# A change to a kernel

A Trainium2 kernel in Tile. Each change is traced through the code before it is run; then its result is given, and at the end why.

## The inputs

From the reference program:

~~~python
D_MODEL = 1024
BATCH = 1
SEQ = 256
DEPTH = 2
PLE_DIM = 256
D_FF = 2752
M_HEADS = 4
M_HEAD_DIM = 256
M_WIDTH = M_HEADS * M_HEAD_DIM
M_CHUNK = 64
CONV_K = 4
A_Q_HEADS = 16
A_KV_HEADS = 4
A_HEAD_DIM = 64
A_GROUP = A_Q_HEADS // A_KV_HEADS
A_WIDTH = A_Q_HEADS * A_HEAD_DIM
A_KV_WIDTH = A_KV_HEADS * A_HEAD_DIM
WINDOW = 128
A_BLOCK = 128
EPS = 1e-6
N_IN = 4 * M_WIDTH + 2 * M_HEADS + A_WIDTH + 2 * A_KV_WIDTH + 2 * D_MODEL
D_MIX = D_MODEL
A_DIM = D_MIX // 4
A_GROUPS = 4
A_CHUNK = 128
B_HEAD_DIM = 128
B_DIM = D_MIX // 2
B_HEADS = B_DIM // B_HEAD_DIM
B_CONV = 4
B_CHUNK = 64
C_HEAD_DIM = 64
C_DIM = D_MIX - A_DIM - B_DIM
C_HEADS = C_DIM // C_HEAD_DIM
C_CONFIGS = ((128, 1), (512, 4), (2048, 16))
C_QBLOCK = 128
ROPE_THETA = 10000.0
IN_SIZES = (A_DIM, A_DIM, 3 * B_DIM, B_DIM, B_HEADS, B_HEADS, C_DIM, C_DIM, C_DIM)
D_IN = sum(IN_SIZES)
D_FF_2 = ((8 * D_MODEL // 3 + 127) // 128) * 128
N_EXPERTS = 8
TOP_K = 2
N_DENSE = (DEPTH + 1) // 2
def setup_inputs(seed=0):
    out = dict(first_inputs(seed))
    for name, value in second_inputs(seed + 1).items():
        if name != "x":
            out[name + "_2"] = value
    return out
def setup_inputs(seed=0):
    import zlib
    import numpy as np
    out = dict(_drawn_inputs(seed))
    spreads = {}
    factors = {'ffn1_norm': 2.697,
     'm_conv_b': 8.0,
     'm_igate_b': 46.714,
     'm_out_norm': 3.387,
     'a_q_norm': 8.0,
     'a_k_norm': 6.312,
     'a_sinks': 31.293,
     'ple_norm': 4.234,
     'a_ln_g_2': 26.464,
     'a_ln_b_2': 25.271,
     'a_bs_2': 22.019,
     'b_norm_g_2': 7.558}
    for name, (base, spread) in spreads.items():
        noise = np.random.default_rng([zlib.crc32(name.encode()), seed]).standard_normal(out[name].shape)
        drawn = base * np.exp(spread * noise) if base else spread * noise
        out[name] = __import__('jax').numpy.asarray(drawn.astype(out[name].dtype))
    for name, factor in factors.items():
        out[name] = (out[name] * factor).astype(out[name].dtype)
    return out
~~~

## The kernel

This version passes the check below. Parts that the changes do not touch are left out, as marked.

~~~python
from contextlib import ExitStack
import ml_dtypes
import numpy as np
import concourse.bass as bass
import concourse.tile as tile
from concourse import mybir
F32 = mybir.dt.float32
F32R = mybir.dt.float32r
BF16 = mybir.dt.bfloat16
I32 = mybir.dt.int32
AF = mybir.ActivationFunctionType
ALU = mybir.AluOpType
AX = mybir.AxisListType
D = 1024
T = 256
KD = D // 128
DEPTH = 2
FF1 = 2752
FF2 = 2816
EPS = 1e-6
NPIECE = 39
NROW = 6
NRAW = 4
NSPLIT = 6
LAG = 2
MIX1 = "vtvtotot"
def n_tiles(n):
    out, c = [], 0
    while n - c >= 1024 or n - c in (512, 768):
        out.append((c, 512))
        c += 512
    r = n - c
    if r > 512:
        a = (r // 2 + 127) // 128 * 128
        out += [(c, a), (c + a, r - a)]
    elif r:
        out.append((c, r))
    return out
def k_tiles(k):
    return [(c, min(128, k - c)) for c in range(0, k, 128)]
def group(s):
    return 4 if s > 256 else 8
def lay_cols(w, tiles=None):
    k, n = w.shape
    parts = []
    for c, s in tiles or n_tiles(n):
        gr = group(s)
        for g in range(0, k // 128, gr):
            m = min(gr, k // 128 - g)
            b = w[g * 128:(g + m) * 128, c:c + s].reshape(m, 128, s)
            parts.append(b.transpose(1, 0, 2).reshape(-1))
    return np.concatenate(parts)
def lay_rows(w):
    k, n = w.shape
    parts = []
    kt = k_tiles(k)
    for i in range(0, len(kt), 2):
        pair = kt[i:i + 2]
        if len(pair) == 2 and pair[1][1] == 128:
            b = w[pair[0][0]:pair[0][0] + 256].reshape(2, 128, n).transpose(1, 0, 2)
            parts.append(b.reshape(-1))
        else:
            for c, s in pair:
                parts.append(w[c:c + s].reshape(-1))
    return np.concatenate(parts)
class FT:
    def __init__(self, K, name, wide=False):
        self.K, self.name, self.wide, self.p = K, name, wide, {}
    def piece(self, i, b, t):
        key = (i, b // 2) if self.wide else (i, b // 4, t)
        if key not in self.p:
            for j in range(2):
                self.p[(j,) + key[1:]] = self.K.piece([128, 2, T] if self.wide else [128, 4, 128], F32R, self.name)
        return self.p[key]
    def blocks(self, i, b, m, t, w=128):
        p = self.piece(i, b, t)
        if self.wide:
            return p[:w, b % 2:b % 2 + m, t * 128:(t + 1) * 128]
        return p[:w, b % 4:b % 4 + m]
    def per(self):
        return 2 if self.wide else 4
    def stat(self, b, t, w=128):
        return tuple(self.blocks(i, b, 1, t, w).rearrange("p k t -> p (k t)") for i in range(2))
    def mov(self, b):
        return tuple(self.piece(i, b, 0)[:, b % 2] for i in range(2))
class Kernel:
    def __init__(self, tc, A, ctx):
        self.tc, self.nc, self.A = tc, tc.nc, A
        nc = self.nc
        pool = lambda name, bufs=1, **k: ctx.enter_context(tc.tile_pool(name=name, bufs=bufs, **k))
        self.cst = pool("cst")
        self.wp = pool("wp")
        self.sm = pool("sm")
        self.act = pool("act")
        self.pm = pool("pm", space=bass.MemoryType.PSUM)
        self.h = self.cst.tile([128, 2, D], F32, name="h")
        self.clock, self.tasks, self.count, self.depth = 0.0, [], 0, 0
    def spawn(self, gen, delay=0.0):
        self.count += 1
        t = [self.clock + delay, self.count, gen, False]
        self.tasks.append(t)
        return t
    def advance(self, t):
        self.depth += 1
        try:
            t[0] = self.clock + next(t[2])
        except StopIteration:
            t[3] = True
            self.tasks.remove(t)
        self.depth -= 1
    def step(self):
        while True:
            ready = [t for t in self.tasks if t[0] <= self.clock]
            if not ready:
                return
            self.advance(min(ready, key=lambda t: t[1]))
    def join(self, *ts):
        while not all(t[3] for t in ts):
            self.step()
            rest = [t for t in ts if not t[3]]
            if rest:
                self.clock = max(self.clock, min(t[0] for t in self.tasks))
    def mm(self, out, lhsT, rhs, start=True, stop=True):
        n = 1
        for d in out.shape[1:]:
            n *= d
        self.clock += max(n, 256) / 2400.0 if lhsT.dtype == F32R else max(n, 128) / 600.0
        return self.nc.tensor.matmul(out, lhsT, rhs, start=start, stop=stop)
    def tr(self, out, src):
        self.clock += 0.11
        return self.nc.tensor.transpose(out, src, self.ident)
    def load_consts(self):
        nc = self.nc
        self.ident = self.const("c_ident", 128)
        self.mhalf = self.cst.tile([128, 32], F32, name="mhalf")
        nc.vector.memset(self.mhalf, -0.5)
        warm = self.small([128, 1], "warm")
        nc.scalar.activation(warm, self.mhalf[:, 0:1], AF.Tanh)
    def load_consts_1(self):
        nc = self.nc
        self.identb = self.cst.tile([128, 128], BF16, name="identb")
        nc.vector.tensor_copy(self.identb, self.ident)
        self.le = self.const("c_le", 128)
        self.gt = self.const("c_gt", 128)
        self.band = self.const("c_band", 256, BF16)
        self.neg = self.band[:, 128:]
        self.ones = self.cst.tile([128, 128], F32, name="ones")
        nc.vector.memset(self.ones, 1.0)
        self.kz = [self.cst.tile([128, 2, T], F32, name=f"kz{j}") for j in range(4)]
        for p in self.kz:
            for c in range(2):
                nc.gpsimd.memset(p[64 - 64 * c:128 - 64 * c, c], 0.0)
    def load_consts_2(self):
        self.cos = self.const("c_cos", 128).rearrange("p (t d) -> p t d", t=2)
        self.sin = self.const("c_sin", 128).rearrange("p (t d) -> p t d", t=2)
        self.dmask = self.const("c_dmask", 256, BF16)
        self.dnum = self.const("c_dnum", 256, BF16)
        self.lev = self.const("c_lev", 128, BF16)
        self.levT = self.const("c_levT", 7 * 128, BF16).rearrange("p (l s) -> p l s", s=128)
        self.iota = self.const("c_iota", 256)
        self.before = self.const("c_before", 64, BF16).rearrange("p (e j) -> p e j", j=8)
    def const(self, name, n, dt=F32):
        t = self.cst.tile([128, n], dt, name=name)
        self.nc.scalar.dma_start(t, self.A[name])
        return t
    def piece(self, shape, dt=F32, name="pc"):
        return self.act.tile(shape, dt, tag="pc", name=name, bufs=NPIECE)
    def row(self, shape):
        return self.act.tile(shape, F32, tag="row", name="row", bufs=NROW)
    def t1(self, shape, name="t1", dt=F32):
        return self.act.tile(shape, dt, tag="t1", name=name, bufs=6)
    def small(self, shape, tag, bufs=1, dt=F32):
        return self.sm.tile(shape, dt, tag=tag, name=tag, bufs=bufs)
    def ps(self):
        tag = "pw" if self.depth else "ps"
        return self.pm.tile([128, 512], F32, tag=tag, name=tag, bufs=4)
    def bcast_row(self, src, n, tag=None, eng=None):
        out = []
        for c in range(0, n, 512):
            m = min(512, n - c)
            t = self.row([128, m]) if tag is None else self.small([128, m], tag)
            (eng or self.nc.scalar).dma_start(t, bass.AP(tensor=src.tensor, offset=src.offset + c, ap=[[0, 128], [1, m]]))
            out.append(t)
        return out if tag is None else out[0]
    def chunk(self, src, off, p, m, s):
        nc = self.nc
        f = m * s
        raw = self.wp.tile([128, 2048], F32, tag="raw", name="raw", bufs=NRAW)
        nc.sync.dma_start(raw[:p, :f], bass.AP(tensor=src.tensor, offset=src.offset + off, ap=[[f, p], [1, f]]))
        out = []
        step = max(1, 1024 // s)
        for j in range(0, m, step):
            n = min(step, m - j)
            wh = self.wp.tile([128, 1024], F32R, tag="wh", name="wh", bufs=NSPLIT)
            wl = self.wp.tile([128, 1024], F32R, tag="wl", name="wl", bufs=NSPLIT)
            r = raw[:p, j * s:(j + n) * s]
            nc.scalar.activation(wh[:p, :n * s], r, AF.Copy)
            nc.vector.tensor_tensor(wl[:p, :n * s], r, wh[:p, :n * s].bitcast(F32), op=ALU.subtract)
            out += [(wh[:p, i * s:(i + 1) * s], wl[:p, i * s:(i + 1) * s]) for i in range(n)]
        return out
    def chunks_cols(self, src, off, k, tiles):
        for i, (c, s) in enumerate(tiles):
            gr = group(s)
            for g in range(0, k // 128, gr):
                m = min(gr, k // 128 - g)
                w = self.chunk(src, off, 128, m, s)
                off += 128 * m * s
                yield i, [(g + j,) + w[j] for j in range(m)]
    def chunks_rows(self, src, off, k, n):
        kt = k_tiles(k)
        for i in range(0, len(kt), 2):
            pair = kt[i:i + 2]
            if len(pair) == 2 and pair[1][1] == 128:
                w = self.chunk(src, off, 128, 2, n)
                off += 256 * n
                yield [(i + j, 128) + w[j] for j in range(2)]
            else:
                for j, (c, s) in enumerate(pair):
                    w = self.chunk(src, off, s, 1, n)
                    off += s * n
                    yield [(i + j, s) + w[0]]
    def mm3(self, ps, a, b, start, stop):
        self.mm(ps, a[0], b[0], start, False)
        self.mm(ps, a[0], b[1], False, False)
        self.mm(ps, a[1], b[0], False, stop)
    def rstd(self, out, var):
        n = 1
        for s in out.shape[1:]:
            n *= s
        e = self.mhalf[:, :n]
        if len(out.shape) == 3:
            e = e.rearrange("p (a b) -> p a b", b=out.shape[2])
        self.nc.gpsimd.tensor_tensor(out, var, e, op=ALU.pow)
    def split(self, dst, b0, m, t, ps, last=128):
        nc = self.nc
        b = b0
        while b < b0 + m:
            n = min(dst.per() - b % dst.per(), b0 + m - b)
            w = 128
            if last != 128 and b + n == b0 + m:
                if n > 1:
                    n -= 1
                else:
                    w = last
            hi, lo = dst.blocks(0, b, n, t, w), dst.blocks(1, b, n, t, w)
            p3 = ps[:w, (b - b0) * 128:(b - b0 + n) * 128].rearrange("p (k t) -> p k t", t=128)
            nc.scalar.activation(hi, p3, AF.Copy)
            nc.vector.tensor_tensor(lo, p3, hi.bitcast(F32), op=ALU.subtract)
            b += n
    def to_T(self, src, n, dst, b0, t, last=128):
        ps = self.ps()
        for j in range(n):
            w = last if j == n - 1 else 128
            self.tr(ps[:w, j * 128:(j + 1) * 128], src[:, j * 128:j * 128 + w])
        self.split(dst, b0, n, t, ps, last)
    def norm_prep(self, gain, wide=False, eng=None):
        nc = self.nc
        gb = self.bcast_row(gain, D, eng=eng)
        x = FT(self, "x", wide)
        def chain(t):
            ss = self.small([128, 2], "ss", 4)
            junk = self.piece([128, D], BF16, "junk")
            nc.scalar.activation(junk, self.h[:, t], AF.Square, accum_out=ss[:, 0:1])
            nc.vector.tensor_scalar(ss[:, 0:1], ss[:, 0:1], 1.0 / D, EPS, op0=ALU.mult, op1=ALU.add)
            self.rstd(ss[:, 1:2], ss[:, 0:1])
            xn = []
            for c in range(2):
                xn.append(self.piece([128, 512], F32, "xn"))
                nc.vector.scalar_tensor_tensor(xn[c], self.h[:, t, c * 512:(c + 1) * 512], ss[:, 1:2], gb[c], op0=ALU.mult, op1=ALU.mult)
            yield 1.5
            for c in range(2):
                self.to_T(xn[c], 4, x, 4 * c, t)
                yield 0.0
            yield 1.0
        return self.prep(x, chain)
    def raw_prep(self, wide=False):
        x = FT(self, "x", wide)
        def chain(t):
            yield 1.0
            for c in range(2):
                self.to_T(self.h[:, t, c * 512:(c + 1) * 512], 4, x, 4 * c, t)
                yield 0.0
            yield 1.0
        return self.prep(x, chain)
    def prep(self, x, chain):
        x.chain, x.task = chain, {}
        return x
    def go(self, x, t, delay=0.0):
        if x is not None:
            x.task[t] = self.spawn(x.chain(t), delay)
    def need(self, x, *ts):
        for t in ts:
            if t in getattr(x, "task", {}):
                self.join(x.task[t])
    def stream(self, chunks, n, use):
        pend = []
        for i, ch in enumerate(chunks):
            use(0, ch)
            self.step()
            pend.append(ch)
            while len(pend) > (LAG if i < LAG or i >= n - LAG else 1):
                use(1, pend.pop(0))
                self.step()
        for ch in pend:
            use(1, ch)
            self.step()
    def proj(self, x, src, off, k, tiles, evac):
        nk = k // 128
        ps = {}
        def use(t, c):
            i, ch = c
            s = tiles[i][1]
            self.need(x, t)
            if ch[0][0] == 0:
                ps[i, t] = self.ps()
            for kk, wh, wl in ch:
                self.mm3(ps[i, t][:, :s], x.stat(kk, t), (wh, wl), kk == 0, kk == nk - 1)
            if ch[-1][0] == nk - 1:
                evac(i, t, ps.pop((i, t))[:, :s])
        self.stream(self.chunks_cols(src, off, k, tiles), sum((nk + group(s) - 1) // group(s) for c, s in tiles), use)
    def proj_T(self, x, src, off, k, tiles, evac):
        self.need(x, 0, 1)
        for i, ch in self.chunks_cols(src, off, k, tiles):
            ps = self.ps()
            s = tiles[i][1]
            for c in range(0, s, 128):
                w = min(128, s - c)
                for kk, wh, wl in ch:
                    self.mm3(ps[:w, 2 * c:2 * c + T], (wh[:, c:c + w], wl[:, c:c + w]), x.mov(kk), kk == 0, kk == k // 128 - 1)
            evac(i, ps)
            self.step()
    def rows_proj(self, x, src, k, evac):
        nb = (k + 127) // 128
        ps = {}
        def use(t, ch):
            self.need(x, t)
            for kk, p, wh, wl in ch:
                if kk == 0:
                    ps[t] = [self.ps() for n in range(2)]
                if ("blk", kk, t) in getattr(x, "task", {}):
                    self.join(x.task["blk", kk, t])
                for n in range(2):
                    self.mm3(ps[t][n], x.stat(kk, t, p), (wh[:, n * 512:(n + 1) * 512], wl[:, n * 512:(n + 1) * 512]),
                             kk == 0, kk == nb - 1)
            if ch[-1][0] == nb - 1:
                evac(t, ps.pop(t))
        self.stream(self.chunks_rows(src, 0, k, D), (nb + 1) // 2 + (1 if k % 128 else 0), use)
    def ffn(self, x, gate, down, ff, evac_down):
        nc = self.nc
        tiles = n_tiles(ff)
# ... lines 351 to 353 left out
        def chain(g, n, b, t, last):
            yield 1.2
            self.to_T(g, n, hT, b, t, last=last)
            yield 1.0
# ... lines 358 to 374 left out
    def add_h(self, scale, nxt):
        def ev(t, ps):
            for n in range(2):
                hs = self.h[:, t, n * 512:(n + 1) * 512]
                self.nc.vector.scalar_tensor_tensor(hs, ps[n], scale, hs, op0=ALU.mult, op1=ALU.add)
            self.go(nxt, t, 1.0)
        return ev
    def conv_silu2(self, out, ps, w, b):
        nc = self.nc
        y = self.t1([128, T], "cy")
        if b is None:
            nc.scalar.activation(y, ps, AF.Copy, scale=w[:, 3:4])
        else:
            nc.scalar.activation(y, ps, AF.Identity, scale=w[:, 3:4], bias=b)
# ... lines 389 to 409 left out
    def row_scale(self, ss, shape, scale, eps, tag):
        r = self.small(shape, tag, 2)
        self.nc.vector.tensor_scalar(r, ss, scale, eps, op0=ALU.mult, op1=ALU.add)
        o = self.small(shape, tag + "o", 2)
        self.rstd(o, r)
        return o
    def swa(self, za, l, haT):
        nc, A, v = self.nc, self.A, self.nc.vector
# ... lines 418 to 422 left out
        def prep(t):
# ... lines 424 to 446 left out
            for j in range(4):
                for c in range(2):
                    p = slice(64 * c, 64 * c + 64)
                    nc.scalar.activation(kz[j][p, c, t * 128:(t + 1) * 128], ps[p, j * 128:(j + 1) * 128], AF.Copy, scale=gq[p, 1:2])
            for b in range(0, 8, 4):
                ps = self.ps()
# ... lines 453 to 456 left out
                for j in (0, 2):
# ... lines 458 to 460 left out
                    nc.scalar.activation(aqT[g][:, :, t * 128:(t + 1) * 128],
                                         ps[:, j * 128:(j + 2) * 128].rearrange("p (j t) -> p j t", t=128), AF.Copy, scale=gq[:, 0:1])
            yield 4.0
        pT = {}
        def unit(t, kv, u, last):
# ... lines 466 to 480 left out
            v.tensor_scalar(nm, mx, -1.0, None, op0=ALU.mult)
            v.tensor_tensor(es, sinks[:, h0:h0 + nh], mx, op=ALU.subtract)
            for j in range(nh):
                nc.scalar.activation(s[:, j], p3[:, j], AF.Exp, bias=nm[:, j:j + 1], scale=0.125, accum_out=den[:, j:j + 1])
# ... lines 485 to 503 left out
        def lane(i):
            for n, un in enumerate(units):
                if n % 2 == i:
                    yield from unit(*un)
# ... lines 508 to 512 left out
        def whole():
            ts = [self.spawn(prep(t)) for t in range(2)]
            while not all(t[3] for t in ts):
                yield 0.5
            ts = [self.spawn(lane(i), 1.5 * i) for i in range(2)]
            while not all(t[3] for t in ts):
                yield 0.5
        return whole()
    def trans_p(self, s, nh, t, pt, u):
        ps = self.ps()
        for b in range(t + 1):
            for j in range(nh):
                self.tr(ps[:, (b * nh + j) * 128:(b * nh + j + 1) * 128], s[:, j, b * 128:(b + 1) * 128])
        for b in range(t + 1):
            self.nc.scalar.activation(pt[b][:, u:u + nh], ps[:, b * nh * 128:(b + 1) * nh * 128].rearrange("p (j t) -> p j t", t=128), AF.Copy)
    def mlstm_decay(self, za, l, P, m):
        nc, A, v = self.nc, self.A, self.nc.vector
# ... lines 530 to 537 left out
        v.tensor_scalar(x, x, 0.0, None, op0=ALU.min)
        v.tensor_tensor(g[:, :, 4:8], x3, sp.rearrange("p (t h) -> p t h", h=4), op=ALU.subtract)
        G = [self.piece([128, 4, 128], F32, "G") for t in range(2)]
        for t in range(2):
# ... lines 542 to 552 left out
        for t in range(2):
            c = slice(4 * t, 4 * t + 4)
            p = [self.piece([128, 4, 128], F32, "mP") for _ in range(t + 1)]
            P.append(p)
            v.tensor_copy(m[:, 0, c], Fp[:, c])
            d = [self.ps() for _ in range(t + 1)]
# ... lines 559 to 572 left out
    def mlstm(self, qT, kT, vt, P, m, so, t, hmT):
# ... lines 574 to 586 left out
        for b in range(t + 1):
# ... lines 588 to 590 left out
            s = self.piece([128, 4, 128], F32, "sT")
            nc.scalar.activation(s, ps.rearrange("p (h k) -> p h k", k=128), AF.Copy)
            sT.append(s)
        if t:
            v.tensor_tensor(den, den, d2, op=ALU.add)
# ... lines 596 to 600 left out
        for h0 in range(0, 4, 2):
            num = self.ps()
            nums.append(num)
            for j in range(2):
                h = h0 + j
# ... lines 606 to 623 left out
    def hybrid_mix(self, l, x, nxt):
        nc, A = self.nc, self.A
        w = A["w_in"][l]
        off = 0
        P2 = lambda n: [[self.piece([128, 512], F32, n) for _ in range(2)] for _ in range(2)]
        tiles = [(0, 392), (392, 384), (776, 384), (1160, 384)]
# ... lines 630 to 632 left out
        def ev(i, t, ps):
            za[t][i] = self.piece([128, tiles[i][1]], F32, "za")
            nc.scalar.activation(za[t][i], ps, AF.Copy)
        self.proj(x, w, off, D, tiles, ev)
        off += D * 1544
# ... lines 638 to 647 left out
        def ev_qk(c, ps):
            qk[c // 2] = self.piece([128, 2, T], F32, "qk")
            for j in range(2):
                self.conv_silu2(qk[c // 2][:, j], ps[:, j * T:(j + 1) * T], cw[:, c + j], cw[:, c + j, 4:5])
        def ev_v(i, t, ps):
            vt[t][i] = self.piece([128, 512], F32, "vt")
            nc.scalar.activation(vt[t][i], ps, AF.Copy)
        def ev_o(i, t, ps):
            o = tho[t][i] = self.piece([128, 512], F32, "tho")
            nc.scalar.activation(o, ps, AF.Tanh, scale=0.5)
            nc.vector.scalar_tensor_tensor(o, o, 1.0, gn[i], op0=ALU.add, op1=ALU.mult)
# ... lines 659 to 671 left out
        def ev(i, t, ps):
            gates[t][i] = self.piece([128, 512], F32, "gate")
            nc.scalar.activation(gates[t][i], ps, AF.Tanh, scale=0.5)
        self.proj(x, w, off, D, t512 * 2, ev)
        self.join(swa)
        def ev(i, t, ps):
            o = gates[t][i]
            nc.vector.scalar_tensor_tensor(o, o, 1.0, ps, op0=ALU.add, op1=ALU.mult)
# ... lines 680 to 682 left out
        def chain(o, i, t):
            yield 1.5
            self.to_T(o, 4, mT, 4 * i, t)
            yield 1.0
        def ev(i, t, ps):
            o, u = gates[t][i], gates[t][2 + i]
            nc.vector.scalar_tensor_tensor(u, u, 1.0, ps, op0=ALU.add, op1=ALU.mult)
            nc.vector.tensor_tensor(o, o, u, op=ALU.add)
            task = self.spawn(chain(o, i, t))
            for j in range(4):
                mT.task["blk", 4 * i + j, t] = task
# ... lines 694 to 696 left out
    def ple(self, l, x, nxt):
        nc, A = self.nc, self.A
# ... lines 699 to 701 left out
        hi, lo = pT.piece(0, 0, 0), pT.piece(1, 0, 0)
        nc.scalar.activation(hi, pr, AF.Copy)
        nc.vector.tensor_tensor(lo, pr, hi.bitcast(F32), op=ALU.subtract)
        pp = [[None] * 2 for _ in range(2)]
        def ev(i, t, ps):
            pp[t][i] = self.piece([128, 512], F32, "pp")
            nc.scalar.activation(pp[t][i], ps, AF.Copy)
        self.proj(pT, A["ple_proj_w"][l], 0, 256, [(0, 512), (512, 512)], ev)
        def ev(t, ps):
            for n in range(2):
                h = self.h[:, t, n * 512:(n + 1) * 512]
                th = self.piece([128, 512], F32, "th")
                nc.scalar.activation(th, ps[n], AF.Tanh, scale=0.5)
                nc.vector.scalar_tensor_tensor(th, th, 1.0, pp[t][n], op0=ALU.add, op1=ALU.mult)
                nc.vector.scalar_tensor_tensor(h, th, 0.5, h, op0=ALU.mult, op1=ALU.add)
            self.go(nxt, t, 2.5)
# ... lines 718 to 746 left out
    def dilated(self, zc, yT, y0):
# ... lines 748 to 751 left out
        for t in range(2):
            parts = [(zc[t][0][:, 8:264], 0), (zc[t][0][:, 264:388], 256), (zc[t][1][:, :132], 380)]
            z = self.piece([128, 8, 64], F32, "rz")
            zf = z.rearrange("p h d -> p (h d)")
            zs.append(zf)
            for p, c in parts:
                nc.scalar.activation(zf[:, c:c + p.shape[-1]], p, AF.Copy)
            r = self.piece([128, 8, 64], F32, "rp")
            for c in range(2):
# ... lines 761 to 765 left out
        for t in range(2):
# ... lines 767 to 770 left out
            p3 = ps.rearrange("p (j t) -> p j t", t=128)
            nc.scalar.activation(qT[:, :, t * 128:(t + 1) * 128], p3[:, :2], AF.Copy)
            for j in range(2):
                for c in range(2):
                    p = slice(64 * c, 64 * c + 64)
                    nc.scalar.activation(kz[j][p, c, t * 128:(t + 1) * 128], p3[p, 2 + j], AF.Copy)
            yield 1.5
        def unit(t, u, pt):
# ... lines 779 to 800 left out
        def out(t, pt):
            o = self.ps()
            for j in range(2):
                for c in range(2):
                    h = 2 * j + c
                    for b in range(t + 1):
                        self.mm(o[64 * c:64 * c + 64, j * 128:(j + 1) * 128],
                                zc[b][1][:, 132 + 64 * h:132 + 64 * (h + 1)], pt[b][:, h], b == 0, b == t)
            self.split(yT, y0, 2, t, o)
        def one(t):
            pt = [self.piece([128, 4, 128], F32, "cpT") for _ in range(t + 1)]
            ts = [self.spawn(unit(t, u, pt), 1.0 * u) for u in range(0, 4, 4 // (t + 1))]
            while not all(x[3] for x in ts):
                yield 0.3
            out(t, pt)
            yield 1.0
        yield from one(0)
        yield from one(1)
    def delta_gates(self, zc, l, be, E):
        nc, A, v = self.nc, self.A, self.nc.vector
# ... lines 821 to 827 left out
        v.tensor_scalar(be, be, 0.5, 0.5, op0=ALU.mult, op1=ALU.add)
# ... lines 829 to 832 left out
        G = [self.piece([128, 4, 128], F32, "dG") for _ in range(2)]
# ... lines 834 to 852 left out
    def delta(self, kqv, be, E, gates, ys):
# ... lines 854 to 861 left out
        def scales(i, o):
            sqs = []
            for g in range(2):
                sqs.append(self.piece([128, 2, T], F32, "dsq"))
                nc.scalar.activation(sqs[-1], kqv[2 * i + g], AF.Square)
            yield 2.0
# ... lines 868 to 876 left out
        v.tensor_tensor(bk, be, kap, op=ALU.mult)
# ... lines 878 to 883 left out
        def m_part(t, b):
            e = E[t] if b == t else E[2]
            ps = self.ps()
            for h in range(4):
                mm(hs(ps, h), k(h, t), k(h, b))
            M = Ms[t, b] = pc("dM")
            for h in range(4):
                v.scalar_tensor_tensor(M[:, h], hs(ps, h), row[:, t, h:h + 1], e[:, h], op0=ALU.mult, op1=ALU.mult)
        def inverse(t):
            b4 = lambda a: a[:, None, :].to_broadcast([128, 4, 128])
            M = Ms[t, t]
# ... lines 895 to 898 left out
            v.tensor_tensor(r, blk(ps), b4(self.levT[:, 0]), op=ALU.mult)
            v.tensor_tensor(r, b4(self.ident), r, op=ALU.subtract)
            yield 1.6
            for l in range(1, 7):
# ... lines 903 to 910 left out
                for h in range(4):
                    mm(hs(ps, h), tT[:, h], y[:, h])
                v.tensor_tensor(r, r, blk(ps), op=ALU.subtract)
                yield 0.9
        def a_part():
# ... lines 916 to 943 left out
        for t, b in order:
            m_part(t, b)
            yield 0.0
            if b == t:
                ts.append(self.spawn(inverse(t), 2.0))
        ts.append(self.spawn(a_part(), 1.0))
        while not all(t[3] for t in ts):
            yield 0.3
        w = []
        for t in range(2):
            vb = As["v", t]
            if t:
                ps = self.ps()
                for h in range(4):
                    mm(hs(ps, h), As["m"][:, h], w[0][:, h])
                v.tensor_tensor(vb, vb, blk(ps), op=ALU.subtract)
                yield 1.0
            ps = self.ps()
            for h in range(4):
                mm(hs(ps, h), R[t][:, h], vb[:, h])
            wt = pc("dw")
            nc.scalar.activation(wt, blk(ps), AF.Copy)
            w.append(wt)
            yield 0.8
            def out(t):
# ... lines 969 to 985 left out
    def trans4(self, a, o):
        ps = self.ps()
        for h in range(4):
            self.tr(ps[:, h * 128:(h + 1) * 128], a[:, h])
        self.nc.scalar.activation(o, ps.rearrange("p (h s) -> p h s", s=128), AF.Copy)
        return o
    def add_ln(self, g, b, nxt, out=None):
        nc, v = self.nc, self.nc.vector
        alpha = (2.0 * DEPTH) ** 0.25
        gb, bb = self.bcast_row(g, D), self.bcast_row(b, D)
        def ev(t, ps, sums=None):
            h = self.h[:, t]
            st = self.small([128, 6], "lst", 2)
            if sums is None:
                sums = st[:, 0:2]
                for n in range(2):
                    c = slice(n * 512, (n + 1) * 512)
                    v.scalar_tensor_tensor(h[:, c], h[:, c], alpha, ps[n], op0=ALU.mult, op1=ALU.add, accum_out=sums[:, n:n + 1])
            v.tensor_tensor(st[:, 2:3], sums[:, 0:1], sums[:, 1:2], op=ALU.add)
            v.tensor_scalar(st[:, 2:3], st[:, 2:3], -1.0 / D, None, op0=ALU.mult)
            junk = self.piece([128, D], BF16, "junk")
            nc.scalar.activation(junk, h, AF.Square, bias=st[:, 2:3], accum_out=st[:, 3:4])
            v.tensor_scalar(st[:, 4:5], st[:, 3:4], 1.0 / D, 1e-5, op0=ALU.mult, op1=ALU.add)
            self.rstd(st[:, 5:6], st[:, 4:5])
            for n in range(2):
                c = slice(n * 512, (n + 1) * 512)
                v.scalar_tensor_tensor(h[:, c], h[:, c], st[:, 2:3], gb[n], op0=ALU.add, op1=ALU.mult)
            for n in range(2):
                c = slice(n * 512, (n + 1) * 512)
                v.scalar_tensor_tensor(h[:, c], h[:, c], st[:, 5:6], bb[n], op0=ALU.mult, op1=ALU.add)
                if out is not None:
                    nc.sync.dma_start(out[:, t, c], h[:, c])
            self.go(nxt, t, 1.0)
        return ev
    def mix2(self, l, x, nxt):
        nc, A, v = self.nc, self.A, self.nc.vector
        w = A["w_in_2"][l]
        off = 0
        cw = self.small([128, 12, 4], "cw2")
        nc.scalar.dma_start(cw, A["conv_2"][l])
        zc = [[None] * 2 for _ in range(2)]
        def ev(i, t, ps):
            zc[t][i] = self.piece([128, 388], F32, "zc")
            nc.scalar.activation(zc[t][i], ps, AF.Copy)
        self.proj(x, w, off, D, [(0, 388), (388, 388)], ev)
        off += D * 776
        be, E, yT = self.small([128, 2, 4], "dbe"), [None] * 3, FT(self, "yT")
        gates = self.spawn(self.delta_gates(zc, l, be, E), 0.5)
        dil = self.spawn(self.dilated(zc, yT, 0), 1.0)
        kqv = {}
        def ev_T(c, ps):
            kqv[c // 2] = self.piece([128, 2, T], F32, "kqv")
            for j in range(2):
                self.conv_silu2(kqv[c // 2][:, j], ps[:, j * T:(j + 1) * T], cw[:, c + j], None)
            if c % 4 == 2:
                kqv["kqv"[c // 4]] = True
        def part(i):
            self.proj_T(x, w, off, D, [(0, 256), (256, 256)], lambda c, ps: ev_T(4 * i + 2 * c, ps))
        ys = [None, None]
        part(0)
        off += D * 512
        delta = self.spawn(self.delta(kqv, be, E, gates, ys), 2.0)
        K = {"ln_g": self.bcast_row(A["a_ln_g_2"][l], 256, "alg"), "ln_b": self.bcast_row(A["a_ln_b_2"][l], 256, "alb")}
        K["ws"] = self.row([128, 4, 128])
        nc.scalar.dma_start(K["ws"], A["a_ws_2"][l])
        nc.gpsimd.tensor_tensor(K["ws"], K["ws"], self.le[:, None, :].to_broadcast([128, 4, 128]), op=ALU.mult)
        K["bs"] = self.small([128, 4], "abs")
        nc.scalar.dma_start(K["bs"], A["a_bs_2"][l])
        gm = []
        def ev(i, t, ps):
            gm.append(self.spawn(self.gmlp(ps, t, K, yT, 2)))
        self.proj(x, w, off, D, [(0, 512)], ev)
        off += D * 512
        part(1)
        off += D * 512
        ng = self.bcast_row(A["b_norm_g_2"][l], 128, "dng")
        v.tensor_scalar(ng, ng, 0.5, None, op0=ALU.mult)
        zs = [None, None]
        def ev(i, t, ps):
            z = zs[t] = self.piece([128, 512], F32, "zs")
            z3 = z.rearrange("p (h d) -> p h d", d=128)
            nc.scalar.activation(z, ps, AF.Tanh, scale=0.5)
            v.scalar_tensor_tensor(z, z, 1.0, ps, op0=ALU.add, op1=ALU.mult)
            v.tensor_tensor(z3, z3, ng[:, None, :].to_broadcast([128, 4, 128]), op=ALU.mult)
        self.proj(x, w, off, D, [(0, 512)], ev)
        off += D * 512
        part(2)
        yT.task = {}
        def fin(t):
            while ys[t] is None:
                yield 0.3
            z3 = zs[t].rearrange("p (h d) -> p h d", d=128)
            yield 3.0
            v.tensor_tensor(z3, z3, ys[t], op=ALU.mult)
            yield 0.8
            self.to_T(zs[t], 4, yT, 4, t)
            yield 1.0
        fs = [self.spawn(fin(t)) for t in range(2)]
        for t in range(2):
            for b in range(8):
                yT.task["blk", b, t] = [dil, dil, gm[t], gm[t]][b] if b < 4 else fs[t]
        self.rows_proj(yT, A["w_out_2"][l], D, self.add_ln(A["ln1_g_2"][l], A["ln1_b_2"][l], nxt))
    def moe(self, x):
        nc, A, v = self.nc, self.A, self.nc.vector
        rw = self.t1([128, KD, 8], "rw")
        nc.scalar.dma_start(rw, A["moe_router_2"])
        rh = [self.t1([128, KD, 8], n, F32R) for n in ("rh", "rl")]
        v.tensor_copy(rh[0], rw)
        v.tensor_tensor(rh[1], rw, rh[0].bitcast(F32), op=ALU.subtract)
        rt = self.small([128, 3, 2, 8], "rt")
        sel, pos, cmb = [rt[:, i] for i in range(3)]
        over = self.small([128, 1], "rover", dt=I32)
        xt = [[[None] * 2 for t in range(2)] for i in range(2)]
        def tokens(t):
            while not x.task[t][3]:
                yield 0.5
            for c in range(2):
                for i in range(2):
                    xt[i][t][c] = self.piece([128, 512], F32R, "xt")
                h = self.h[:, t, c * 512:(c + 1) * 512]
                nc.scalar.activation(xt[0][t][c], h, AF.Copy)
                v.tensor_tensor(xt[1][t][c], h, xt[0][t][c].bitcast(F32), op=ALU.subtract)
                nc.scalar.activation(h, h, AF.Copy, scale=(2.0 * DEPTH) ** 0.25)
        def router():
            while not (x.task[0][3] and x.task[1][3]):
                yield 0.5
            ps = self.ps()
            for k in range(KD):
                self.mm3(ps[:8, :T], (rh[0][:, k], rh[1][:, k]), x.mov(k), k == 0, k == KD - 1)
            lT = self.t1([8, T], "lT")
            nc.scalar.activation(lT, ps[:8, :T], AF.Copy)
            yield 0.5
            ps = self.ps()
            for t in range(2):
                nc.tensor.transpose(ps[:, 8 * t:8 * t + 8], lT[:, t * 128:(t + 1) * 128], self.ident[:8, :8])
            yield 0.5
            self.route(ps[:, :16].rearrange("p (t e) -> p t e", e=8), sel, cmb)
            yield 2.5
            ps = self.ps()
            mm = self.mm
            mm(ps[:, 0:8], self.le, sel[:, 0])
            mm(ps[:, 8:16], self.ones, sel[:, 0], True, False)
            mm(ps[:, 8:16], self.le, sel[:, 1], False, True)
            mm(ps[:, 16:24], self.ones, sel[:, 0], True, False)
            mm(ps[:, 16:24], self.ones, sel[:, 1], False, True)
            v.tensor_tensor(pos, ps[:, 0:16].rearrange("p (t e) -> p t e", e=8), sel, op=ALU.mult)
            v.tensor_scalar(pos, pos, -1.0, None, op0=ALU.add)
            top = self.small([128, 2], "rtop")
            v.tensor_reduce(top[:, 0:1], ps[:, 16:24], AX.X, ALU.max)
            v.tensor_scalar(top[:, 0:1], top[:, 0:1], -128.0, 0.0, op0=ALU.add, op1=ALU.max)
            v.tensor_copy(over, top[:, 0:1])
            yield 1.0
        routed = self.spawn(router())
        for t in range(2):
            self.spawn(tokens(t))
        g = [None] * 2
        def ev(i, t, ps):
            if i == 0:
                g[t] = self.piece([128, 512], F32, "ga")
                nc.scalar.activation(g[t], ps, AF.Silu)
            else:
                v.tensor_tensor(g[t], g[t], ps, op=ALU.mult)
        self.proj(x, A["moe_gu_2"], 0, D, n_tiles(FF2)[:1] * 2, ev)
        self.join(routed)
        sums = self.small([128, 2, 2], "sums")
        self.experts(xt, pos, cmb, 0, sums, g)
        n = nc.values_load(over[0:1, 0:1], min_val=0, max_val=128)
        with self.tc.If(n > 0):
            self.experts(xt, pos, cmb, 128, sums)
        return sums
    def route(self, ps, sel, cmb):
        nc, v = self.nc, self.nc.vector
        lg = self.small([128, 2, 8], "lg")
        c = self.small([128, 2, 2, 8, 8], "rc")
        st = self.small([128, 4], "rst")
        full = [128, 2, 8, 8]
        v.tensor_copy(lg, ps)
        this, other = lg[:, :, :, None].to_broadcast(full), lg[:, :, None, :].to_broadcast(full)
        v.tensor_reduce(st[:, 0:2], lg, AX.X, ALU.max)
        v.tensor_scalar(st[:, 0:2], st[:, 0:2], -1.0, None, op0=ALU.mult)
        v.tensor_tensor(c[:, 0], other, this, op=ALU.is_gt)
        v.tensor_tensor(c[:, 1], other, this, op=ALU.is_equal)
        for t in range(2):
            nc.scalar.activation(lg[:, t], lg[:, t], AF.Exp, bias=st[:, t:t + 1])
        v.tensor_tensor(c[:, 1], c[:, 1], self.before[:, None].to_broadcast(full), op=ALU.mult)
        v.tensor_tensor(c[:, 0], c[:, 0], c[:, 1], op=ALU.add)
        v.tensor_reduce(sel, c[:, 0], AX.X, ALU.add)
        v.tensor_scalar(sel, sel, 1.5, None, op0=ALU.is_lt)
        v.tensor_tensor(cmb, lg, sel, op=ALU.mult)
        v.tensor_reduce(st[:, 2:4], cmb, AX.X, ALU.add)
        v.reciprocal(st[:, 2:4], st[:, 2:4])
        v.tensor_tensor(cmb, cmb, st[:, 2:4, None].to_broadcast([128, 2, 8]), op=ALU.mult)
    def gather(self, xt, pos, cmb, e0, first, out, g=None):
        nc, v = self.nc, self.nc.vector
        s = self.piece([128, 2, 2, 128], F32, "S")
        sr = self.piece([128, 2, 2, 128], F32R, "Sr")
        for t in range(2):
            for j in range(2):
                v.tensor_scalar(s[:, t, j], self.iota[:, first:first + 128], pos[:, t, e0 + j:e0 + j + 1], None, op0=ALU.is_equal)
        nc.scalar.activation(sr, s, AF.Copy)
        yield 1.5
        if g:
# ... lines 1188 to 1192 left out
            p3 = ps.rearrange("p (b s) -> p b s", s=128)
            nc.scalar.activation(hh[0], p3, AF.Copy)
            v.tensor_tensor(hh[1], p3, hh[0].bitcast(F32), op=ALU.subtract)
            out.append(hh)
        xe = FT(self, "xe", wide=True)
        for k in range(0, KD, 2):
            for i in range(2):
                ps = self.ps()
                for kk in range(2):
                    f = (k + kk) * 128
                    for t in range(2):
                        self.mm(ps[:, kk * T:(kk + 1) * T], xt[i][t][f // 512][:, f % 512:f % 512 + 128],
                                sr[:, t].rearrange("p j s -> p (j s)"), t == 0, t == 1)
                nc.scalar.activation(xe.piece(i, k, 0), ps.rearrange("p (k s) -> p k s", k=2), AF.Copy)
            yield 0.0 if g else 3.0
        ps = self.ps()
# ... lines 1209 to 1211 left out
        sT = self.piece([128, 2, 2, 128], F32R, "ST")
        nc.scalar.activation(sT, ps.rearrange("p (j t s) -> p j t s", j=2, t=2), AF.Copy)
        ps = self.ps()
        cm = self.small([128, 2], "cm", 2)
# ... lines 1216 to 1221 left out
    def experts(self, xt, pos, cmb, first, sums, g=None):
        nc, A, v = self.nc, self.A, self.nc.vector
        tiles = n_tiles(FF2)
# ... lines 1225 to 1228 left out
        def back(e, down, sT, cm):
            j = e % 2
            yh = []
            for c in range(2):
                yh.append([self.piece([128, 512], F32R, "yh") for _ in range(2)])
                nc.scalar.activation(yh[c][0], down[c], AF.Copy, scale=cm[:, j:j + 1])
                v.scalar_tensor_tensor(yh[c][1], down[c], cm[:, j:j + 1], yh[c][0].bitcast(F32), op0=ALU.mult, op1=ALU.subtract)
            yield 2.0
            for t in range(2):
# ... lines 1238 to 1247 left out
        def turn(g, nb, hh):
            yield 1.2
            ps = self.ps()
            for b in range(nb):
                self.tr(ps[:, b * 128:(b + 1) * 128], g[:, b * 128:(b + 1) * 128])
            hh += [self.piece([128, 4, 128], F32R, "hh") for _ in range(2)]
            p3 = ps[:, :nb * 128].rearrange("p (b s) -> p b s", s=128)
            nc.scalar.activation(hh[0][:, :nb], p3, AF.Copy)
            v.tensor_tensor(hh[1][:, :nb], p3, hh[0][:, :nb].bitcast(F32), op=ALU.subtract)
            yield 1.0
        def up(x, n, j, gen):
            s = tiles[n][1]
            g = self.piece([128, 512], F32, "ga")
            for m in range(2):
                ps = self.ps()
                for _ in range(KD // group(s)):
                    i, ch = next(gen)
                    for kk, wh, wl in ch:
                        self.mm3(ps[:, :s], x.stat(kk, j), (wh, wl), kk == 0, kk == KD - 1)
                    self.step()
                if m == 0:
# ... lines 1269 to 1273 left out
        def dn(n, hT, task, down, gen):
            for _ in range(tiles[n][1] // 256):
                for kk, p, wh, wl in next(gen):
                    self.join(task)
                    if kk == 0:
                        down.extend(self.ps() for _ in range(2))
                    b = kk - tiles[n][0] // 128
                    for c in range(2):
                        self.mm3(down[c], (hT[0][:, b], hT[1][:, b]), (wh[:, c * 512:(c + 1) * 512], wl[:, c * 512:(c + 1) * 512]),
                                 kk == 0, kk == FF2 // 128 - 1)
                self.step()
        prev, last = None, None
        for e in range(8):
# ... lines 1287 to 1291 left out
            n0 = 1 if g and e == 0 else 0
            gen_gu = self.chunks_cols(A["moe_gu_2"], e * size_gu + n0 * 2 * D * tiles[0][1], D, [x for x in tiles[n0:] for _ in range(2)])
            gen_dn = self.chunks_rows(A["moe_dn_2"], e * size_dn, FF2, D)
            for n in range(nt):
# ... lines 1296 to 1307 left out
    def run(self, x, out):
        nc, A = self.nc, self.A
        rows = lambda a: a.rearrange("(t p) d -> p t d", p=128)
        nc.sync.dma_start(self.h[:, 0], rows(x)[:, 0])
        self.load_consts()
        y = self.norm_prep(A["ffn1_norm"][0], eng=nc.sync)
        self.go(y, 0)
        self.need(y, 0)
        def second(x):
            nc.sync.dma_start(self.h[:, 1], rows(x)[:, 1])
            self.load_consts_1()
            yield from y.chain(1)
# ... lines 1320 to 1347 left out
NEG = -1.0e30
def consts():
# ... lines 1350 to 1355 left out
    for l in range(7):
        b = 1 << l
        lev.append((i[:, None] // (2 * b) == i[None, :] // (2 * b)) & (i[:, None] // b % 2 == 1) & (i[None, :] // b % 2 == 0))
    lev = [m.astype(np.float32) for m in lev]
    off = 128 + i[:, None] - np.arange(256)[None, :]
# ... lines 1361 to 1366 left out
    return {
# ... lines 1368 to 1373 left out
        "c_iota": np.tile(np.arange(256, dtype=np.float32), (128, 1)),
        "c_before": half(np.tile((np.arange(8)[None, :] < np.arange(8)[:, None]).astype(np.float32).reshape(-1), (128, 1))),
# ... lines 1376 to 1418 left out
def lay_pairs(a, b, tiles):
    return np.concatenate([lay_cols(m, [t]) for t in tiles for m in (a, b)])
def lay_moe(I):
    return {
        "moe_router_2": I["moe_router_2"][0].reshape(KD, 128, 8).transpose(1, 0, 2).copy(),
        "moe_gu_2": np.concatenate([lay_pairs(a, b, n_tiles(FF2)) for a, b in zip(I["moe_w_gate_2"][0], I["moe_w_up_2"][0])]),
        "moe_dn_2": np.concatenate([lay_rows(w) for w in I["moe_w_down_2"][0]]),
    }
def layout(I):
    I = {k: np.asarray(v) for k, v in I.items()}
# ... lines 1429 to 1442 left out
def kernel(**inputs):
# ... lines 1444 to 1446 left out
    arrays, A = {}, {}
    for name, a in layout(inputs).items():
        name_d = f"in_{name}_dram"
        arrays[name_d] = np.ascontiguousarray(a)
        A[name] = nc.dram_tensor(name_d, a.shape, mybir.dt.from_np(a.dtype), kind="ExternalInput").ap()
    out = nc.dram_tensor("out_0_dram", (T, D), F32, kind="ExternalOutput").ap()
    with tile.TileContext(nc) as tc, ExitStack() as ctx:
        Kernel(tc, A, ctx).run(A["x"], out)
    r = run_bass_kernel_spmd(nc, [arrays], core_ids=[0])
    return r.results[0]["out_0_dram"].reshape(1, T, D)
~~~

## The check

Each version is built for the chip and then run in the instruction-level simulator with its race detector on. The run must end, and the outputs must be finite and agree with the reference within bounds. A version can fail by a data race, a semaphore race, a deadlock, NaN or inf, wrong values, a read of memory that it has not written, or a refusal by the build. The simulator fills memory that was never written with NaN and refuses most reads of bytes that still belong to an earlier tile. Tile gives a tile its slot at its first write; tiles of one tag take their slots in the order in which the code first writes them, while other ready work may be reordered; a deadlock over slots is found when the kernel is built.

## Change 1, to the kernel above

~~~diff
--- before.py
+++ after.py
@@ -23,6 +23,7 @@
 NRAW = 4
 NSPLIT = 6
 LAG = 2
+NEARLY = 3
 MIX1 = "vtvtotot"
 def n_tiles(n):
     out, c = [], 0
@@ -95,6 +96,7 @@
         self.pm = pool("pm", space=bass.MemoryType.PSUM)
         self.h = self.cst.tile([128, 2, D], F32, name="h")
         self.clock, self.tasks, self.count, self.depth = 0.0, [], 0, 0
+        self.early = {}
     def spawn(self, gen, delay=0.0):
         self.count += 1
         t = [self.clock + delay, self.count, gen, False]
@@ -185,9 +187,17 @@
     def chunk(self, src, off, p, m, s):
         nc = self.nc
         f = m * s
+        out = []
+        for q in self.early.pop((src.tensor.name, src.offset + off), []):
+            wh = self.wp.tile([128, 1024], F32R, tag="wh", name="wh", bufs=NSPLIT)[:, :512]
+            wl = self.wp.tile([128, 1024], F32R, tag="wl", name="wl", bufs=NSPLIT)[:, :512]
+            nc.scalar.activation(wh, q, AF.Copy)
+            nc.vector.tensor_tensor(wl, q, wh.bitcast(F32), op=ALU.subtract)
+            out += [(wh, wl)]
+        if out:
+            return out
         raw = self.wp.tile([128, 2048], F32, tag="raw", name="raw", bufs=NRAW)
         nc.sync.dma_start(raw[:p, :f], bass.AP(tensor=src.tensor, offset=src.offset + off, ap=[[f, p], [1, f]]))
-        out = []
         step = max(1, 1024 // s)
         for j in range(0, m, step):
             n = min(step, m - j)
@@ -198,6 +208,11 @@
             nc.vector.tensor_tensor(wl[:p, :n * s], r, wh[:p, :n * s].bitcast(F32), op=ALU.subtract)
             out += [(wh[:p, i * s:(i + 1) * s], wl[:p, i * s:(i + 1) * s]) for i in range(n)]
         return out
+    def ahead(self, src, off):
+        q = self.early[src.tensor.name, src.offset + off] = []
+        for j in range(4):
+            q.append(self.piece([128, 512], F32, "early"))
+            self.nc.sync.dma_start(q[j], bass.AP(tensor=src.tensor, offset=src.offset + off + j * 512, ap=[[2048, 128], [1, 512]]))
     def chunks_cols(self, src, off, k, tiles):
         for i, (c, s) in enumerate(tiles):
             gr = group(s)
@@ -1087,6 +1102,8 @@
         self.rows_proj(yT, A["w_out_2"][l], D, self.add_ln(A["ln1_g_2"][l], A["ln1_b_2"][l], nxt))
     def moe(self, x):
         nc, A, v = self.nc, self.A, self.nc.vector
+        for i in range(NEARLY):
+            self.ahead(A["moe_gu_2"], i * 512 * 512)
         rw = self.t1([128, KD, 8], "rw")
         nc.scalar.dma_start(rw, A["moe_router_2"])
         rh = [self.t1([128, KD, 8], n, F32R) for n in ("rh", "rl")]
~~~

### Trace

1. The diff, hunk by hunk.
 - `NEARLY = 3`: a constant, the number of chunks fetched early.
 - `self.early = {}`: a Python dict on the Kernel object, with no memory on the chip.
 - `chunk`: looks up `(src.tensor.name, src.offset + off)`. On a hit it takes one `wh` and one `wl` slot for each of the four queued pieces, splits the piece into them and returns before `raw` is taken.
 - `ahead`: takes four `pc` pieces [128, 512] F32 and starts four DMAs on the sync queue.
 - `moe`: calls `ahead` three times on entry, at offsets 0, 262144 and 524288.

2. Do the keys and addresses match? `n_tiles(2816)` gives five tiles of 512 and one of 256, so `n_tiles(FF2)[:1] * 2` is `[(0, 512), (0, 512)]`. `group(512)` is 4 and `k // 128` is 8, so each tile has two chunks with m = 4, s = 512. `off += 128 * m * s` adds 262144, so the four chunks sit at 0, 262144, 524288 and 786432. `i * 512 * 512` names the first three. Both sides build the key from the same `A["moe_gu_2"]`, so chunks 0, 1 and 2 hit and chunk 3 takes the old path.

3. Is the data right? The old load uses `ap=[[f, p], [1, f]]` with f = 2048; block j is columns j*512 to j*512+511 of each partition's row. The new load uses offset `off + j * 512` with `[[2048, 128], [1, 512]]`, the same elements. The returned list has four (wh, wl) pairs in block order, and `chunks_cols` indexes `w[j]` for j in 0..3. The values agree.

4. Could a later reader pop a stale entry? `self.early.pop` removes the entry while the kernel is traced. A later expert call at offset 0, inside the `If`, would find no entry and load `raw`. That closes it.

5. Operand legality. The activation reads F32 from SBUF and writes F32R in SBUF; the subtract has two SBUF inputs, both starting at partition 0, hence in one quadrant. DMA writes SBUF from DRAM. All are forms that `chunk` already uses. The `pc` piece is 2 KiB per partition like `[128, 4, 128]` F32, so the tag's slot does not grow, and no tag is added.

6. `pc` occupancy. Twelve early pieces, plus eight for a wide `x` (2 splits times 4 block pairs; `x.mov` shows it is wide), eight `xt` and two `ga` make 30 of 39. What else is live on entry from the preceding layers is partly in left-out lines, so this count cannot be finished. It is left open and the verdict does not rest on it.

7. `wh` and `wl` occupancy. NSPLIT is 6. On the old path `step = max(1, 1024 // s)` is 2, so one chunk of four blocks takes two `wh` slots. On the early path each block takes its own [128, 1024] slot and uses only `[:, :512]`, so one chunk takes four. Question: how many chunks must be live at once?

8. `stream` by hand, with n = 2 + 2 = 4. The bound is `LAG if i < LAG or i >= n - LAG else 1`; i = 0, 1 meet the first test and i = 2, 3 the second, so it is 2 throughout.
 - i = 0: `use(0, ch0)`; pend holds 1.
 - i = 1: `use(0, ch1)`; pend holds 2.
 - i = 2: `use(0, ch2)`; pend holds 3, so `use(1, ch0)` runs.
 - i = 3: `use(0, ch3)`, then `use(1, ch1)`.
 - End: `use(1, ch2)`, `use(1, ch3)`.
 So ch0, ch1 and ch2 are all written before ch0's last reader in code order. On the old path that is 3 × 2 = 6 slots, exactly NSPLIT. On the early path it is 3 × 4 = 12 slots against 6.

9. Slots for the early path. ch0 takes `wh` 1 to 4, ch1 takes 5 and 6, and ch1's third block needs the seventh tile. Its slot must come from a ch0 tile, and every ch0 tile is still to be read by the matmuls of `use(1, ch0)`. Question: can the scheduler move `use(1, ch0)` forward, since it needs only ch0's weights and `x` for t = 1? Reordering of ready work is allowed, so code order alone does not prove a hang.

10. What `use(1, ch0)` writes. `if ch[0][0] == 0: ps[i, t] = self.ps()` opens accumulators. The calls in code order are ps[0,0] in `use(0, ch0)`; ps[1,0] in `use(0, ch2)`, because ch2 is the first chunk of tile 1 and starts at block 0; ps[0,1] in `use(1, ch0)`. All come from one call level, since `self.depth` is the same in each, and so carry one tag. Tiles of one tag are first written in the order the code writes them, so ps[0,1] cannot be first written before ps[1,0].

11. The cycle.
 - `wh` tile 7 (ch1, block 2) waits for a ch0 slot to be released.
 - That release waits for the matmuls of `use(1, ch0)`.
 - The first of those writes ps[0,1], which waits for the first write of ps[1,0].
 - That write is the first matmul of `use(0, ch2)`, which reads ch2's first `wh`, tile 9.
 - Tile 9 is first written after tile 7, in the order of tag `wh`.
 The loop closes on itself, and no reordering of other work breaks it. Having four PSUM buffers in the tag does not help, because the obstacle is the order of first writes and not a lack of banks.

12. Is any ch0 slot freed otherwise? All four blocks of ch0 are read in both `use(0, ch0)` and `use(1, ch0)`: `for kk, wh, wl in ch` runs the full chunk for each t. None is freed early. Slots from chunks of the previous projection only help tiles 1 to 6 start. Tag `wl` has the same count.

13. Remaining places. The early DMAs are ordered with their readers by the dependencies that Tile tracks, and the pieces are written before they are read, so there is no race or unwritten read there. Values would be right if the schedule could finish.

14. Weighing. Addresses, keys, operands and the tag's slot size hold. The slot count for `wh`/`wl` does not: 12 needed against 6, and the PSUM first-write order ties `wh` into a cycle that every schedule meets. The forecast is a deadlock over slots, found when the kernel is built; any pressure on `pc` would point the same way.

Verdict before the run: it deadlocks (chance of passing: 4 in 100).

### Result

The version deadlocked.

~~~text
DeadlockException: Deadlock detected!
Tile raw_17124 (needed by I-17125, InstDMACopy from kernel.py::200) is waiting for a slot of tag 'raw' (without tag= or offset=, a tile's tag is its name) of pool 'wp' (bufs=4); all of that tag's slots are held by raw_16888, raw_17056, raw_17078, raw_17102.
Tile wh_16748 (needed by I-16750, InstActivation from kernel.py::194) is waiting for a slot of tag 'wh' (without tag= or offset=, a tile's tag is its name) of pool 'wp' (bufs=6); all of that tag's slots are held by wh_16701, wh_16705, wh_16709, wh_16713, wh_16740, wh_16744.
If the tiles on a line above must be live at the same time, raise bufs= for their tag or give some of them another tag.
  line 1470, in kernel: with tile.TileContext(nc) as tc, ExitStack() as ctx:
~~~

## Trying a fix

Steps 7 to 11 found it: wh_16748 is the seventh tile; wh_16701 to wh_16713 are the first early chunk's four, wh_16740 and wh_16744 the second's two. The raw_17124 line likely follows from it. Packing two 512-column blocks per wh and wl tile restores two tiles per chunk.

~~~diff
--- before.py
+++ after.py
@@ -189,10 +189,13 @@
         f = m * s
         out = []
-        for q in self.early.pop((src.tensor.name, src.offset + off), []):
-            wh = self.wp.tile([128, 1024], F32R, tag="wh", name="wh", bufs=NSPLIT)[:, :512]
-            wl = self.wp.tile([128, 1024], F32R, tag="wl", name="wl", bufs=NSPLIT)[:, :512]
-            nc.scalar.activation(wh, q, AF.Copy)
-            nc.vector.tensor_tensor(wl, q, wh.bitcast(F32), op=ALU.subtract)
-            out += [(wh, wl)]
+        early = self.early.pop((src.tensor.name, src.offset + off), [])
+        for j in range(0, len(early), 2):
+            wh = self.wp.tile([128, 1024], F32R, tag="wh", name="wh", bufs=NSPLIT)
+            wl = self.wp.tile([128, 1024], F32R, tag="wl", name="wl", bufs=NSPLIT)
+            for i in range(2):
+                hi, lo = wh[:, i * 512:(i + 1) * 512], wl[:, i * 512:(i + 1) * 512]
+                nc.scalar.activation(hi, early[j + i], AF.Copy)
+                nc.vector.tensor_tensor(lo, early[j + i], hi.bitcast(F32), op=ALU.subtract)
+                out += [(hi, lo)]
         if out:
             return out
~~~

Three live chunks now need 3 × 2 = 6 slots of wh and of wl, exactly NSPLIT, as on the old path, so the cycle opens. No tile, tag or byte is added. The remaining risk is tag pc: the trace counts 30 of 39 pieces, and pieces of left-out lines could be live beside them. Earlier pieces should drain independently of the early ones, so a pass is likely. Chance of passing: 88 in 100.

The patched version passed the check.

The run confirms that two blocks per `wh` and `wl` tile let the build order the kernel and that the values agree; it was not run on a chip. It does not show how many `pc` slots were in use. The patch cures the fault and gives up none of the change: three chunks are still fetched early. `ahead` and the `raw` path needed no mending. The `raw` wait went away although the patch leaves the `raw` path as it was, so it did follow from the `wh` and `wl` shortage.

## Why change 1 failed

The rule is that a tile holds its whole slot however few columns are used, and frees it only after its last use, here its last reader. The shortage comes from that rule, from the tag's fixed `bufs` and from `stream`, which writes three chunks before the first is read for t = 1. Before the change `step = max(1, 1024 // s)` put two 512-wide blocks in each tile, so that the three chunks just fitted in `NSPLIT`.

On a chip. The build stops while the instructions are being ordered, so no program exists and nothing reaches a chip.

The trace in hindsight. Steps 7 to 11 decided it, and they hold. Step 9's prediction that the second chunk's third block is the seventh tile is what the message shows. The result settles the `wh` shortage; the PSUM link of steps 10 and 11 is not named by the message and rests on the printed code and on the order of first writes. Step 6 rested on left-out lines and stayed open; the message lists no wait on `pc`, and the patched version takes the same twelve early pieces and passed.

To carry over. When a change adds a second way to fill a shared tag, count the slots one chunk takes on the new path against the old, multiply by the chunks the consumer loop holds before its first release, and compare with `bufs`. An excess deadlocks only where the releasing reads cannot be scheduled ahead of the write that waits, which is what steps 9 to 11 check.
